# A change to a kernel

A Trainium2 kernel in Tile. Each change is traced through the code before it is run; then its result is given, and at the end why.

## The inputs

From the reference program:

~~~python
D_MODEL = 1024
BATCH = 1
SEQ = 2048
DEPTH = 1
DEC_BATCH = 1
DEC_SEQ = 32
PAST_LEN = 1024
CHUNK = 64
BAND_CHUNKS = 8
ATT_WINDOW = BAND_CHUNKS * CHUNK
A_HEADS = 8
A_HEAD_DIM = D_MODEL // 16
A_WIDTH = A_HEADS * A_HEAD_DIM
REL_MAX = 128
N_REL = (CHUNK - 1) + REL_MAX + 1
B_HEADS = 8
B_HEAD_DIM = D_MODEL // 16
B_WIDTH = B_HEADS * B_HEAD_DIM
B_QKV = 3 * B_WIDTH
CONV_W = 4
GDN_CHUNK = 64
SPLIT_SIZES = (A_WIDTH, A_WIDTH, A_WIDTH, A_WIDTH, B_QKV, B_WIDTH, B_HEADS, B_HEADS, D_MODEL, D_MODEL)
IN_DIM = 4 * A_WIDTH + B_QKV + B_WIDTH + 2 * B_HEADS + 2 * D_MODEL
ALPHA = (2 * DEPTH) ** 0.25
BETA = (8 * DEPTH) ** -0.25
LN_EPS = 1e-5
NORM_EPS = 1e-6
kernel_name = 'hybrid_chunkband_gdn_streaming_step'
~~~

The reference program's inputs, by name, type and shape:

~~~text
x_prompt: float32 [1, 2048, 1024]
x_sample: float32 [1, 32, 1024]
cache_attn_k: float32 [1, 1, 512, 8, 64]
cache_attn_v: float32 [1, 1, 512, 8, 64]
state_conv: float32 [1, 1, 3, 1536]
state_gdn: float32 [1, 1, 8, 64, 64]
ln0_g: float32 [1024]
ln0_b: float32 [1024]
w_in: float32 [1, 1024, 6160]
rel_bias: float32 [1, 8, 192]
conv_w: float32 [1, 4, 1536]
a_log: float32 [1, 8]
dt_bias: float32 [1, 8]
gdn_norm_w: float32 [1, 64]
w_branch_a: float32 [1, 512, 1024]
w_branch_b: float32 [1, 512, 1024]
w_out: float32 [1, 1024, 1024]
ln_g: float32 [1, 1024]
ln_b: float32 [1, 1024]
~~~

## The kernel

This version passes the check below. Parts that the changes do not touch are left out, as marked.

~~~python
import heapq
import math
from collections import deque
from contextlib import ExitStack
import concourse.bass as bass
import concourse.tile as tile
from concourse import mybir
from concourse._compat import with_exitstack
from concourse.masks import make_identity
F32 = mybir.dt.float32
F32R = mybir.dt.float32r
F16 = mybir.dt.float16
# ... lines 13 to 16 left out
PSUM = bass.MemoryType.PSUM
DRAM = bass.MemoryType.DRAM
P = 128
D = 1024
KD = D // P
SEQ = 2048
DEC = 32
T = SEQ + DEC
HALF = SEQ // 2
NH = 8
NP = NH // 2
HD = 64
CH = 64
BAND = 512
KEYS = BAND + P
NREL = 192
# ... lines 33 to 42 left out
NPAR, NSIDE = 4, 3
# ... lines 44 to 49 left out
for _p in range(1, NP):
    ORDER += [(_p, 0), (_p, 1), (_p, 2), (_p - 1, 3)] + [None] * FILL[_p]
ORDER += [(NP - 1, 3)]
# ... lines 53 to 62 left out
AB_BLOCKS = [[(0, 512, 0), (512, 512, 0)], [(0, 512, 0), (512, 512, 0), (HALF, DEC, 0)]]
HCOLS = [HALF, HALF + DEC]
HS = (slice(0, HD), slice(HD, P))
class Stream:
    def __init__(self, gen, clock):
        self.gen, self.clock, self.last = gen, clock, None
class Gate:
    def __init__(self, flow, n):
        self.flow, self.free, self.queue = flow, [0.0] * n, deque()
    def ask(self, s):
# ... lines 73 to 75 left out
        else:
            self.queue.append(s)
    def give(self):
        t = self.flow.cur.clock
        if self.queue:
            s = self.queue.popleft()
            s.clock = max(s.clock, t)
# ... lines 83 to 88 stand in the diff
    def ask(self, s):
        if self.at is None:
            self.queue.append(s)
        else:
            s.clock = max(s.clock, self.at)
            self.flow.push(s)
    def done(self):
        self.at = self.flow.cur.clock
# ... lines 97 to 100 left out
class Queue:
    def __init__(self, flow):
        self.items, self.count = deque(), Gate(flow, 0)
    def put(self, x):
        self.items.append(x)
        self.count.give()
    def get(self):
        yield self.count
        return self.items.popleft()
class Flow:
    def __init__(self):
        self.heap, self.n, self.busy = [], 0, {}
        self.cur = Stream(None, 0.0)
# ... lines 114 to 116 left out
    def start(self, gen, at=None):
        self.push(Stream(gen, self.cur.clock if at is None else at))
    def run(self, until=None):
        outer = self.cur
        while self.heap and (until is None or until.at is None):
            s = heapq.heappop(self.heap)[2]
            self.cur = s
# ... lines 124 to 127 left out
            if what is None:
# ... lines 129 to 134 left out
        outer.clock = max(outer.clock, self.cur.clock)
        self.cur = outer
        assert until is None or until.at is not None, "a stream waits for good"
    def spend(self, key, cost):
        s = self.cur
        if key == "PE":
            t = s.clock if s.last == key else s.clock + HOP_PE
        else:
            t = s.clock + (HOP_SAME if s.last == key else HOP)
        t = max(t, self.busy.get(key, 0.0)) + cost
        self.busy[key] = s.clock = t
        s.last = key
    def transfer(self, queue, size):
        start = max(self.cur.clock + 0.2, self.busy.get(queue, 0.0)) + 0.5
# ... lines 149 to 157 left out
class Engine:
    def __init__(self, flow, eng, key):
        self.flow, self.eng, self.key, self.table = flow, eng, key, False
    def price(self, name, a, k):
# ... lines 162 to 173 left out
        far = any(getattr(x, "space", None) == PSUM for x in ins + [out])
# ... lines 175 to 178 left out
        more = sum(not isinstance(k.get(x, 0.0), (int, float, type(None)))
                   for x in ("scale", "bias", "accum_out", "scalar1", "scalar2"))
        if self.key == "S":
# ... lines 182 to 185 left out
            return (0.05 if far else 0.093) + 0.093 * more + n / 1200.0
        fast = name in ("tensor_copy", "tensor_scalar") and not far
        return (0.125 if far else 0.068) + 0.06 * more * fast + n / (1920.0 if fast else 960.0)
# ... lines 189 to 197 left out
def trunk(ctx: ExitStack, tc: tile.TileContext, x_p, x_s, cache_k, cache_v, st_conv, st_gdn,
# ... lines 199 to 201 left out
    ctx.enter_context(tc.manual_schedule())
    flow = Flow()
    V = Engine(flow, nc.vector, "V")
    S = Engine(flow, nc.scalar, "S")
    G = Engine(flow, nc.gpsimd, "G")
    PE = Engine(flow, nc.tensor, "PE")
    nc.scalar.preload_act_table_set("exp_and_others")
    def dma(dst, src, eng=nc.sync):
        eng.dma_start(dst, src)
        n = 4
        for k in dst.shape:
            n *= k
        n = max(n, n // (4 * dst.shape[-1]) * 768)
# ... lines 215 to 229 stand in the diff
    gc_dram = dram.tile([NH, GCOLS], F32, name="gc_dram")
    ext_row = dram.tile([NH, 768], F32, name="ext_row")
    ext_dram = [dram.tile([P, 768], F32, name=f"ext_dram{h}") for h in range(NH)]
    kst_dram = [dram.tile([P, 2, BAND], F16, name=f"kst_d{p}") for p in range(NP)]
    v_dram = [dram.tile([P, BAND], F32, name=f"v_d{p}") for p in range(NP)]
# ... lines 235 to 243 left out
    state = const.tile([P, NP, HD], F32, name="state")
    state_s = const.tile([P, NP, HD], F32, name="state_s")
# ... lines 246 to 260 left out
    def power(out, sums):
        yield bank["b"]
        ps = pt("b")
        PE.matmul(ps[:, 0:1], tiny[:], sums, start=True, stop=True)
        yield
        V.tensor_scalar(out=out, in0=ps[:, 0:1], scalar1=1e-24, scalar2=None, op0=ALU.add)
# ... lines 267 to 270 left out
        V.tensor_scalar(out=out.bitcast(I32), in0=out.bitcast(I32), scalar1=0x7F800000, scalar2=None,
                        op0=ALU.bitwise_and)
    def norm_params(sp):
# ... lines 274 to 277 left out
        ps = pt("b")
# ... lines 279 to 284 left out
        V.scalar_tensor_tensor(out=top[:, 0], in0=ln0gT[:], scalar=-1.0, in1=ln0gT[:], op0=ALU.mult, op1=ALU.max)
        V.scalar_tensor_tensor(out=top[:, 1], in0=ln0bT[:], scalar=-1.0, in1=ln0bT[:], op0=ALU.mult, op1=ALU.max)
        V.scalar_tensor_tensor(out=top[:, 0], in0=top[:, 0], scalar=D ** 0.5, in1=top[:, 1], op0=ALU.mult, op1=ALU.add)
        V.tensor_tensor(out=top[:, 1], in0=top[:, 0], in1=top[:, 0], op=ALU.mult)
        V.tensor_reduce(out=h_scale[:, 0:1], in_=top[:, 1], axis=AX.X, op=ALU.add)
        yield
        yield from power(h_scale[:, 1:2], h_scale[:, 0:1])
        V.reciprocal(out=h_scale[:, 2:3], in_=h_scale[:, 1:2])
        V.tensor_scalar(out=ln0gT[:], in0=ln0gT[:], scalar1=h_scale[:, 1:2], scalar2=None, op0=ALU.mult)
        V.tensor_scalar(out=ln0bT[:], in0=ln0bT[:], scalar1=h_scale[:, 1:2], scalar2=None, op0=ALU.mult)
        scaled.done()
    def setup(sp):
# ... lines 297 to 304 left out
        for p in range(NP):
# ... lines 306 to 317 left out
        ps = pt("b")
# ... lines 319 to 322 left out
        V.tensor_scalar(out=gnw[:], in0=ps[:, 84:85], scalar1=0.5, scalar2=None, op0=ALU.mult)
        bank["b"].give()
        yield
        S.activation(out=nalog[:], in_=alog[:], func=AF.Exp)
        V.tensor_scalar(out=nalog[:], in0=nalog[:], scalar1=-1.0, scalar2=None, op0=ALU.mult)
    def setup2(sp):
        rr = sp.tile([NH, NREL], F32, name="rr")
        yield dma(rr[:], rel_rev)
# ... lines 331 to 350 left out
    def build_h(half, xpool, nx):
# ... lines 352 to 363 left out
        def one(b, t, rows):
# ... lines 365 to 370 left out
            st = xpool.tile([P, 2, 6], F32, tag="st", bufs=nx, name=f"st{gt}")
# ... lines 372 to 384 left out
            todo = [2, 2, 2]
# ... lines 386 to 444 left out
    class Job:
        def __init__(self, half, wid, src, evac=None, key=None, cols=P, blocks=None):
            self.wid = wid
            self.half, self.src, self.evac, self.cols, self.key, self.slots = half, src, evac, cols, key, ()
            self.end = self.two = False
            self.blocks = blocks or BLOCKS[half]
# ... lines 451 to 477 left out
        for _ in range(NRAW):
            yield raw_gate
        front_w.done()
    def divide():
        while True:
# ... lines 483 to 486 left out
            sc = w_scale[:, job.wid:job.wid + 1]
# ... lines 488 to 508 left out
    def multiply():
        while True:
            some, todo = [], [(0, 0)]
            while todo:
                bi, which = todo.pop(0)
                if which == len(some):
                    some.append((yield from q_w.get()))
                    job = some[which][0]
                    if which == 0:
                        todo = [(b, w) for b in range(len(job.blocks)) for w in range(1 + job.two)][1:]
# ... lines 519 to 524 left out
                job, wh, wl = some[which]
                c0, n, gcol = job.blocks[bi]
# ... lines 527 to 530 left out
                yield bank["pj"]
                ps = pt("pj")
# ... lines 533 to 540 left out
                for k in range(KD):
                    PE.matmul(ps[:, 0:n], wh[:, k], hl[:, k, :], start=False, stop=(k == KD - 1))
                    if k == KD - 1:
                        last = bi == len(job.blocks) - 1
                        if job.end and (bi == 0 or last):
                            h_free[0 if bi == 0 else 1].give()
                        if last:
# ... lines 548 to 550 left out
                if job.end and job.half == 1:
                    if last:
# ... lines 553 to 557 left out
    w_ready = {(br, k, c): mark() for br in range(2) for k in range(NP) for c in range(2)}
    w_ready.update({("o", k, c): mark() for k in range(KD) for c in range(2)})
    def split(hi, lo, wr, give, eng, t, m):
        yield t
        S.copy(out=hi, in_=wr)
# ... lines 563 to 567 left out
    def split_w(br, k, c, wr, t, give=None):
# ... lines 569 to 571 left out
    def claim_w(br):
# ... lines 573 to 579 left out
        ts = [pool.tile([P, NP, 512], F32R, tag=n, bufs=1, name=f"w{n}{br}") for n in names]
        wres[br] = [ts[0::2], ts[1::2]]
        claimed[br].done()
    def leave():
        for _ in range(2):
# ... lines 585 to 587 left out
    def carries():
        for src, dst in ((carry, nc_p), (carry_s, nc_s)):
            for q in range(3):
# ... lines 591 to 593 left out
                ps = pt("b")
# ... lines 595 to 602 left out
    def job_gate(half, br, f):
        def evac(bi, c0, n, gcol, ps):
# ... lines 605 to 607 left out
            bank["pj"].give()
            yield
            yield dma(sig_dram[br][f][:, gcol:gcol + n], t[:, 0:n])
            sig_slots.give()
        wid = 32 + 8 * br + f
        return Job(half, wid, [(0, w_in[wid])], evac)
# ... lines 614 to 619 stand in the diff
        done = mark()
        def chunked(ap):
            return ap.rearrange("p (c i) -> p c i", i=CH)
# ... lines 623 to 628 left out
        def diag(name, bufs):
            ts = []
            for i in range(bufs):
                t = bp.tile([P, 8, P], F32, name=f"{name}{i}")
                V.memset(t[:], 0.0)
                ts.append(t)
# ... lines 635 to 642 stand in the diff
        class Block:
            pass
        def block(p, b):
# ... lines 646 to 648 left out
            k.prep, k.side = mark(), mark()
            if p is None:
                k.nch = NP
                k.gcol, k.beta = col[:, 0, :, nch_all - 1], col[:, 1, :, nch_all - 1]
                k.negc = negc[:, :, nch_all - 1]
                k.state = [state_s[:, q, :] for q in range(NP)]
            else:
# ... lines 656 to 658 left out
                k.negc = negc[:, p, cs]
                k.state = [state[:, p, :]] * 8
            return k
        blocks = [[block(p, b) for b in range(2)] for p in range(NP)]
        sample = block(None, 0) if last else None
        order = [k for pair in blocks for k in pair]
        if last:
            order.append(sample)
            sample.qk = bp.tile([P, 2, NP * CH], F32, name="qk_s")
            sample.v = bp.tile([P, NP * CH], F32, name="v_s")
            sample.z = bp.tile([P, NP, DEC], F32, name="z_s")
            G.memset(sample.qk[:], 0.0)
            G.memset(sample.v[:], 0.0)
# ... lines 672 to 679 stand in the diff
            def decay(bi, c0, n):
                w = max(n, CH)
                ab = raw[:, c0:c0 + w] if bi < 2 else raw_s[:, 0:w]
                t1 = bp.tile([P, 512], F32, tag="ex", bufs=1, name="row1")[0:NH]
                t2 = bp.tile([P, 8, HD], F32, tag="e_in", bufs=1, name="row2")[0:NH].rearrange("p c i -> p (c i)")
                yield tail_slot
# ... lines 686 to 692 left out
                V.tensor_scalar(out=be, in0=be, scalar1=0.5, scalar2=0.5, op0=ALU.mult, op1=ALU.add)
# ... lines 694 to 698 left out
                V.scalar_tensor_tensor(out=t2[:, 0:n], in0=a, scalar=0.0, in1=t1[:, 0:n], op0=ALU.max, op1=ALU.add)
                V.tensor_scalar(out=t2[:, 0:n], in0=t2[:, 0:n], scalar1=nalog[:], scalar2=None, op0=ALU.mult)
                V.tensor_tensor_scan(out=ab[0:NH, 0:w], data0=reset[:, 0:w], data1=t2[:, 0:w], initial=0.0,
                                     op0=ALU.mult, op1=ALU.add)
                tail_slot.give()
# ... lines 704 to 707 left out
                cps = pt("b")[:, 0:nb * 40].rearrange("p (c r) -> p c r", r=40)
# ... lines 709 to 719 left out
                nv = negc[:, :, cb:cb + nb]
# ... lines 721 to 725 left out
            def evac(bi, c0, n, gcol, ps):
                nonlocal raw, raw_s
                if bi == 0:
                    raw = bp.tile([P, 32, 32], F32, tag="sys_p", bufs=2, name="ab")[:].rearrange("p j i -> p (j i)")
                    G.memset(raw[0:40, 0:HALF], 0.0)
                    if last:
# ... lines 732 to 737 left out
                V.scalar_tensor_tensor(out=ab[0:40], in0=ps[0:40, 0:n], scalar=inv[0:40], in1=ab[0:40], op0=ALU.mult,
                                       op1=ALU.add)
                bank["pj"].give()
                yield
                V.tensor_scalar(out=ab[0:NH], in0=ab[0:NH], scalar1=dtb[:], scalar2=None, op0=ALU.add)
                S.activation(out=ab[32:40], in_=ab[32:40], func=AF.Tanh, scale=0.5)
                yield
                decays.put(lambda: decay(bi, c0, n))
            return evac, ()
        def conv(raw, f, n, out):
# ... lines 748 to 750 left out
            for t in range(1, 4):
                V.scalar_tensor_tensor(out=acc[:, 0:n], in0=raw[:, t:t + n], scalar=cwT[:, f, t:t + 1],
                                       in1=acc[:, 0:n], op0=ALU.mult, op1=ALU.add)
# ... lines 754 to 757 left out
            V.scalar_tensor_tensor(out=out, in0=e[:, 0:n], scalar=1.0, in1=acc[:, 0:n], op0=ALU.add, op1=ALU.mult)
            yield
        def worker(todo):
            while True:
                f = yield from todo.get()
                yield from f()
        def job_conv(p, i):
            f = 4 * i + p
            raw = raw_s = None
            def begin():
# ... lines 768 to 770 left out
                if last:
                    raw_s = bp.tile([P, 3 + DEC], F32, tag="raw_s", bufs=2, name=f"raws{p}{i}")
                    G.tensor_copy(raw_s[:, 0:3], carry_s[:, f, :])
            def finish(b):
                k = blocks[p][b]
# ... lines 776 to 784 left out
                if b == 1:
                    G.tensor_copy(carry[:, f, :], raw[:, HALF:HALF + 3])
                    if last:
                        G.tensor_copy(carry_s[:, f, :], raw_s[:, DEC:DEC + 3])
                        cs = slice(p * CH, p * CH + DEC)
                        yield from conv(raw_s, f, DEC, sample.qk[:, i, cs] if i < 2 else sample.v[:, cs])
                        if p == NP - 1 and i:
                            (sample.qk_ready if i == 1 else sample.v_ready).done()
                    raw_slots.give()
            def evac(bi, c0, n, gcol, ps):
# ... lines 795 to 801 left out
                bank["pj"].give()
                yield
                if bi == 0:
                    todo.put(lambda: finish(0))
                elif bi == len(BLOCKS[half]) - 1:
                    todo.put(lambda: finish(1))
            return evac, (raw_slots,)
        def job_z(p):
            def evac(bi, c0, n, gcol, ps):
# ... lines 811 to 815 left out
                V.scalar_tensor_tensor(out=t[:, 0:m], in0=t[:, 0:m], scalar=1.0, in1=ps[:, 0:m],
                                       op0=ALU.add, op1=ALU.mult)
                if m < n:
                    V.scalar_tensor_tensor(out=sample.z[:, p, :], in0=t[:, m:n], scalar=1.0, in1=ps[:, m:n],
                                           op0=ALU.add, op1=ALU.mult)
                bank["pj"].give()
# ... lines 822 to 824 left out
                if bi == 0:
                    blocks[p][0].z_ready.done()
                elif bi == len(BLOCKS[half]) - 1:
                    blocks[p][1].z_ready.done()
                    if last and p == NP - 1:
                        sample.z_ready.done()
            return evac, ()
        def prep():
            yield decay_done
            for k in order:
                yield e_slot
                nch = k.nch
                n = nch * CH
                gcb = k.gcb = bp.tile([P, 512], F32, tag="gcb", bufs=1, name="gcb")
                g0 = half * HALF
                for h in range(2):
                    if k.p is None:
                        src = gc_dram[:].rearrange("(p h) t -> h p t", h=2)[h:h + 1, :, SEQ:SEQ + CH]
                        t = dma(chunked(gcb[HS[h], 0:n]), src.to_broadcast([HD, NP, CH]))
                    else:
                        c0 = g0 + k.b * 512
                        t = dma(gcb[HS[h], 0:n], gc_dram[2 * k.p + h:2 * k.p + h + 1, c0:c0 + n].to_broadcast([HD, n]))
                yield t
                e_in = k.e_in = bp.tile([P, 8, HD], F32, tag="e_in", bufs=1, name="e_in")
                V.tensor_tensor(out=e_in[:, 0:nch], in0=chunked(gcb[:, 0:n]), in1=bcast(k.gcol, nch), op=ALU.subtract)
                yield
                for h in range(2):
                    G.affine_select(out=hv(e_in, h)[:, 0:nch], in_=hv(e_in, h)[:, 0:nch],
                                    pattern=[[0, nch], [1, HD]], base=0, channel_multiplier=-1,
                                    compare_op=ALU.is_ge, fill=NEG)
# ... lines 855 to 861 stand in the diff
                S.activation(out=ex[:, 0:n], in_=gcb[:, 0:n], func=AF.Exp)
                S.activation(out=s_k, in_=s_k, func=AF.Exp)
                yield
                V.tensor_copy(s_l, chunked(ex[:, 0:n])[:, :, CH - 1])
                k.prep.done()
        def lengths(k, i, ss, ps, sq):
# ... lines 868 to 874 left out
            for h in range(2):
                V.tensor_scalar(out=hv(ss, h)[:, i, 0:nch], in0=sv[:, 0:nch, h], scalar1=0.25, scalar2=NORM_EPS,
                                op0=ALU.mult, op1=ALU.add)
# ... lines 878 to 881 left out
        def by_token(src, nch, put):
            m = nch // 2
            yield bank["b"]
            ps = pt("b")
# ... lines 886 to 893 left out
            bank["b"].give()
            yield
        def side(k, ss):
# ... lines 897 to 904 stand in the diff
                yield
            e_slot.give()
            swap = bp.tile([P, 2, 8], F32, tag="low", bufs=3, name="swap")
            for h in range(2):
                S.copy(out=swap[HS[1 - h], :, 0:nch], in_=k.sc[HS[h], 0:3:2, 0:nch])
            yield
            def scale(i, o, h):
                x = k.sc[HS[h], 2 * i, o:nch:2] if o == h else swap[HS[o], i, o:nch:2]
                return x.unsqueeze(2).to_broadcast([HD, nch // 2, HD])
            def put_k(o, h, v):
                V.tensor_tensor(out=k.kdb[HS[h], o:nch:2, HS[h]], in0=v, in1=scale(1, o, h), op=ALU.mult)
            def put_v(o, h, v):
                x = scale(0, o, h)
                if k.p is None:
                    V.tensor_tensor(out=k.v_t[HS[h], o:nch:2], in0=v, in1=x, op=ALU.mult)
                else:
# ... lines 921 to 928 stand in the diff
            bank["b"].give()
            if k.p is not None:
                qk_slots.give()
            G.tensor_tensor(out=k.rr[:, 0:nch], in0=ss[:, 0, 0:nch], in1=expo[:, 0, 0:nch], op=ALU.pow)
            yield k.v_ready
            yield from by_token(k.v, nch, put_v)
            if k.p is not None:
                v_slots.give()
            k.side.done()
        def local():
            for k in order:
                yield from system(k)
# ... lines 941 to 958 stand in the diff
            bank["b"].give()
            inv = bp.tile([P, 8], F32, tag="inv", bufs=2, name="inv")
            V.reciprocal(out=inv[:, 0:nch], in_=ss[:, 1, 0:nch])
# ... lines 962 to 965 left out
            for g0 in range(0, nch, 4):
                g1 = min(nch, g0 + 4)
                yield bank["b"]
                ps = pt("b")
                for c in range(g0, g1):
                    PE.matmul(ps[:, (c - g0) * P:(c - g0 + 1) * P], kb[:, c, :], qk[:, :, c * CH:(c + 1) * CH],
# ... lines 972 to 974 left out
                V.tensor_tensor(out=p_c[:, g0:g1], in0=pv[:, :, 1, :], in1=e_p[:, g0:g1], op=ALU.mult)
                yield
                for h in range(2):
                    V.tensor_tensor(out=qkb[HS[h], g0:g1, HS[h]], in0=hv(pv, h)[:, :, 0, :],
# ... lines 979 to 985 stand in the diff
            q_sys.put((k, t))
            flow.start(side(k, ss))
        def solve():
            while True:
                k, t = yield from q_sys.get()
                sys_p = bp.tile([P, 32, 32], F32, tag="sys_p", bufs=2, name="sys_p")
                sys_u = bp.tile([P, 8, 32], F32, tag="sys_u", bufs=2, name="sys_u")
                sys_t = bp.tile([P, 8, 32], F32, tag="sys_t", bufs=2, name="sys_t")
                G.memset(sys_u[:], 0.0)
# ... lines 995 to 1006 stand in the diff
                nr = j // 4 + 1
                w = 31 - j
                if nr == 1:
                    V.tensor_scalar(out=sys_t[:, 0, 0:w], in0=sys_p[:, j, j + 1:32], scalar1=sys_u[:, 0, j:j + 1],
                                    scalar2=None, op0=ALU.mult)
                else:
                    V.tensor_tensor(out=sys_t[:, 0:nr, 0:w], in0=sys_u[:, 0:nr, j:j + 1].to_broadcast([P, nr, w]),
                                    in1=sys_p[:, j:j + 1, j + 1:32].to_broadcast([P, nr, w]), op=ALU.mult)
                V.tensor_tensor(out=sys_u[:, 0:nr, j + 1:32], in0=sys_u[:, 0:nr, j + 1:32],
# ... lines 1016 to 1025 stand in the diff
            yield t
            tu_t = bp.tile([P, 8, 32], F32, tag="tu_t", bufs=1, name="tu_t")
            V.transpose(out=tu_t[:, 0:nch], in_=tu[:, 0:nch])
            for h in range(2):
                for b in range(2):
                    r0 = h * HD + b * 32
                    S.copy(out=ub[r0:r0 + 32, 0:nch, r0:r0 + 32], in_=tu[r0:r0 + 32, 0:nch])
# ... lines 1033 to 1035 left out
            for h in range(2):
                r0 = h * HD
                yield bank["ba"[h]]
                ps = pt("ba"[h])
                banks_.append(ps)
                for c in range(nch):
                    PE.matmul(ps[r0 + 32:r0 + 64, c * 32:(c + 1) * 32], p_c[r0:r0 + 32, c, 32:64], tu_t[r0:r0 + 32, c, :],
# ... lines 1043 to 1053 left out
                              tu[r0:r0 + 32, c, :], start=True, stop=True)
            yield
            for h in range(2):
                r0 = h * HD
# ... lines 1058 to 1104 stand in the diff
            n = nch * CH
            yield tail_slot
            sq = bp.tile([P, 512], F32, tag="po", bufs=2, name="sqo")
            S.activation(out=chunked(sq[:, 0:n]), in_=k.v_t[:, 0:nch], func=AF.Square)
# ... lines 1109 to 1111 left out
            V.tensor_reduce(out=m0, in_=chunked(sq[:, 0:n]), axis=AX.X, op=ALU.add)
            lens = k.rr[:, 0:nch]
            if k.p is not None:
# ... lines 1115 to 1120 left out
            V.tensor_scalar(out=m0, in0=m0, scalar1=1.0 / HD, scalar2=NORM_EPS, op0=ALU.mult, op1=ALU.add)
# ... lines 1122 to 1126 left out
            G.tensor_tensor(out=k.v_t[:, 0:nch], in0=k.v_t[:, 0:nch], in1=bcast(m2, nch), op=ALU.mult)
# ... lines 1128 to 1130 left out
            if k.p is None:
                gb = bp.tile([P, NP, DEC], F32, tag="gs", bufs=1, name="gs")
                for h in range(2):
                    yield bank["a"]
                    ps = pt("a")
                    for c in range(nch):
                        PE.matmul(ps[HS[h], c * CH:(c + 1) * CH], k.v_t[HS[h], c, :], ident[HS[h], HS[h]],
# ... lines 1138 to 1141 left out
                    for q in range(NP):
# ... lines 1143 to 1145 left out
            else:
# ... lines 1147 to 1151 left out
                ps = pt("a")
                for c in range(4):
                    PE.transpose(ps[:, c * P:(c + 1) * P], k.v_t[:, 2 * c:2 * c + 2, :].rearrange("p c d -> p (c d)"), ident[:])
# ... lines 1155 to 1160 left out
                                           scalar=gz[:], in1=zv, op0=ALU.mult, op1=ALU.mult)
                bank["a"].give()
                yield
# ... lines 1164 to 1186 stand in the diff
        KW = base + HALF
        done = mark()
        vf_slot, vt_slots, kst_slots, q_slots, z_slots, turn_slot = gate(1), gate(2), gate(2), gate(2), gate(1), gate(1)
        ro_slots, bias_slots, vs_slot, sample_slot = gate(2), [gate(2), gate(1)], gate(2), gate(1)
        last_block = len(BLOCKS[half]) - 1
        class Pair:
            pass
        low_q = []
        for i in range(2):
# ... lines 1196 to 1198 left out
            low_q.append(t)
        pairs = []
        for p in range(NP):
# ... lines 1202 to 1206 left out
            pairs.append(k)
        def biases():
            for k in pairs:
                k.bias = []
                for h in range(2):
                    yield bias_slots[h]
                    b = ap.tile([P, KEYS], F32, tag=f"bias{h}", bufs=2 - h, name=f"bias{k.p}{h}")
                    k.bias.append(b)
# ... lines 1215 to 1222 left out
        def rows_out(src, n, dst, p):
            for t in range(0, n, P):
                m = min(P, n - t)
                yield bank["b"]
                ps = pt("b")
# ... lines 1228 to 1230 left out
                S.copy(out=ro[:m], in_=ps[:m, 0:P])
# ... lines 1232 to 1235 left out
        def job_v(k):
            p = k.p
            vf = vt = t0 = None
            def begin():
# ... lines 1240 to 1242 left out
                t0 = dma(vf[:, 0:BAND], v_dram[p][:]) if last else 0.0
            def rest():
                if not last:
# ... lines 1246 to 1253 left out
                for t in range(0, KW // P, 4):
# ... lines 1255 to 1258 left out
                    ps = pt("b")
# ... lines 1260 to 1264 left out
                    S.copy(out=vt[:, t:t + 4, 0, :], in_=pv)
# ... lines 1266 to 1270 left out
                if last:
# ... lines 1272 to 1274 left out
                    ps = pt("b")
                    PE.transpose(ps[:DEC, 0:P], vf[:, KW:KW + DEC], ident[:])
                    k.v_s = ap.tile([DEC, P], F32, tag="v_s", bufs=2, name="v_s")
                    S.copy(out=k.v_s[:], in_=ps[:DEC, 0:P])
# ... lines 1279 to 1282 left out
            def evac(bi, c0, n, gcol, ps):
# ... lines 1284 to 1286 left out
                bank["pj"].give()
# ... lines 1288 to 1514 left out
        def sample(k):
# ... lines 1516 to 1599 left out
    def all_jobs():
        for half in range(2):
            for what in [None] * HEAD[half] + ["ab"] + ORDER:
                if what is None:
                    yield rest[half].pop(0)
                elif what == "ab":
                    yield Job(half, 48, [(0, w_ab[:, :, 0:NH]), (32, w_ab[:, :, NH:2 * NH])], key=(1, None, 0), cols=HD,
                              blocks=AB_BLOCKS[half])
# ... lines 1608 to 1618 left out
        ahead, half = [], None
# ... lines 1620 to 1637 left out
    def last_weights():
        x_t = []
        for _ in range(3):
            yield x_slots
            x_t.append(fp.tile([P, D], F32, tag="xt", bufs=3, name="wr")[:])
# ... lines 1643 to 1688 left out
        S.copy(out=ghi[:, p, 0:n], in_=glo[:, p, 0:n].bitcast(F32))
# ... lines 1690 to 1709 left out
    def order(b):
        todo = [(f, br) for f in range(KD) for br in range(2)]
# ... lines 1712 to 1714 left out
    def merge():
        yield jobs_done
        for b in range(NB):
# ... lines 1718 to 1747 left out
            for f, br in order(b):
# ... lines 1749 to 1767 left out
                def evac(f=f, sg=sg, ps=ps, t=t, parts=parts, both=both):
                    yield t
                    V.scalar_tensor_tensor(out=sg[:, 0:n], in0=sg[:, 0:n], scalar=1.0, in1=ps[:, 0:n],
                                           op0=ALU.add, op1=ALU.mult)
# ... lines 1772 to 1778 left out
            for t in (2, 0, 1) if n > FB else (0, 1):
# ... lines 1780 to 1783 left out
                for c in range(2):
                    cs = slice(c * 512, (c + 1) * 512)
                    name = ("pj", "b")[c]
                    yield bank[name]
                    ps = pt(name)
# ... lines 1789 to 1804 left out
    def sg_ahead():
        yield jobs_near
        for b in range(NB):
            n = FB if b < NB - 1 else FW
            for f, br in order(b):
# ... lines 1810 to 1815 left out
    class Rows:
# ... lines 1817 to 1824 left out
    def x_load(w, gt, rows):
        w.ready, w.half_done = mark(), mark()
        w.xt = xt = fp.tile([P, D], F32, tag="xt", bufs=3, name="xt")
        w.st = fp.tile([P, 2, 6], F32, tag="fst", bufs=3, name="fst")
        yield dma(xt[:rows], x_s if rows < P else x_p[gt * P:(gt + 1) * P, :])
        yield rows_ready
        V.tensor_scalar(out=xt[:rows], in0=xt[:rows], scalar1=mv[:rows, gt, 0:1],
                        scalar2=mv[:rows, gt, 1:2], op0=ALU.subtract, op1=ALU.mult)
# ... lines 1833 to 1836 left out
        eng.tensor_tensor(out=xt[:rows], in0=xt[:rows], in1=rowv["l0b"][:rows], op=ALU.add)
        w.ready.done()
    def finish(w, gt, rows, c, ps, end):
# ... lines 1840 to 1843 left out
        for part in parts:
            V.scalar_tensor_tensor(out=xt[:rows, cs], in0=part, scalar=0.5, in1=xt[:rows, cs],
                                   op0=ALU.mult, op1=ALU.add)
        bank[("pj", "b")[c]].give()
        yield
        V.bn_stats(out=w.st[:rows, c, :], in_=xt[:rows, cs])
# ... lines 1850 to 1855 left out
        V.bn_aggr(out=m2[:rows], in_=w.st[:rows])
        V.tensor_scalar(out=m2[:rows, 1:2], in0=m2[:rows, 1:2], scalar1=LN_EPS, scalar2=None, op0=ALU.add)
# ... lines 1858 to 1861 left out
        V.scalar_tensor_tensor(out=xt[:rows], in0=xt[:rows], scalar=m2[:rows, 0:1], in1=rowv["lng"][:rows],
                               op0=ALU.subtract, op1=ALU.mult)
        yield
        V.scalar_tensor_tensor(out=xt[:rows], in0=xt[:rows], scalar=m2[:rows, 1:2], in1=rowv["lnb"][:rows],
                               op0=ALU.mult, op1=ALU.add)
        yield
        yield dma(y_s if rows < P else y_p[gt * P:(gt + 1) * P, :], xt[:rows])
# ... lines 1869 to 1875 stand in the diff
        flow.start(setup(xp), 20.0)
        flow.start(setup2(xp), 30.0)
        flow.start(spread(), 100.0)
# ... lines 1879 to 1881 left out
    for half in range(2):
        stack, make, done = phase_b(half)
        enter(1, half, make)
        flow.run(done)
        stack.close()
        if half:
            wr_pool.append(ctx.enter_context(tc.tile_pool(name="wr0", bufs=1)))
            wr_open.done()
            gp = ctx.enter_context(tc.tile_pool(name="gp", bufs=1, reuse_waits="tile"))
            for gen in (load_g(), sg_ahead(), merge()):
                flow.start(gen)
        ap, stack, make, done = phase_a(half)
        enter(0, half, make)
        if half == 0:
            flow.start(build_h(1, ap, 4), flow.cur.clock + AHEAD)
        if half == 0:
            flow.run(done)
            flow.run(l_ready[1][8])
            stack.close()
        else:
            for p in range(NP):
                dma(ng_p[2 * p:2 * p + 2].rearrange("h k v -> (h k) v"), state[:, p, :])
                dma(ng_s[2 * p:2 * p + 2].rearrange("h k v -> (h k) v"), state_s[:, p, :])
            flow.start(carries(), flow.cur.clock + 20.0)
            flow.run(done)
            stack.close()
    fp = ctx.enter_context(tc.tile_pool(name="fp", bufs=1, reuse_waits="tile"))
# ... lines 1909 to 1912 left out
    fr = ctx.enter_context(tc.tile_pool(name="fr", bufs=1, side="right", reuse_waits="tile"))
# ... lines 1914 to 1920 left out
def kernel(**inputs):
# ... lines 1922 to 1926 left out
    a = {k: np.asarray(v) for k, v in inputs.items()}
# ... lines 1928 to 1940 left out
    arrays = {k: np.ascontiguousarray(v) for k, v in arrays.items()}
# ... lines 1942 to 1945 left out
    args = [nc.dram_tensor("in_" + k, v.shape, _mybir.dt.from_np(v.dtype), kind="ExternalInput").ap()
            for k, v in arrays.items()]
# ... lines 1948 to 1950 left out
    r = _run(nc, [{"in_" + k: v for k, v in arrays.items()}], core_ids=[0]).results[0]
    shapes = [(1, SEQ, D), (1, DEC, D), (1, 1, BAND, NH, HD), (1, 1, BAND, NH, HD), (1, 1, 3, 1536),
              (1, 1, NH, HD, HD), (1, 1, DEC, NH, HD), (1, 1, DEC, NH, HD), (1, 1, 3, 1536), (1, 1, NH, HD, HD)]
    return tuple(r["out_" + k].reshape(s) for (k, _), s in zip(outs, shapes))
~~~

## The check

Each version is built for the chip and then run in the instruction-level simulator with its race detector on. The run must end, and the outputs must be finite and agree with the reference within bounds. A version can fail by a data race, a semaphore race, a deadlock, NaN or inf, wrong values, a read of memory that it has not written, or a refusal by the build. The simulator fills memory that was never written with NaN and refuses most reads of bytes that still belong to an earlier tile. Tile gives a tile its slot at its first write; tiles of one tag take their slots in the order in which the code first writes them, while other ready work may be reordered; a deadlock over slots is found when the kernel is built.

## Change 1, to the kernel above

~~~diff
--- before.py
+++ after.py
@@ -83,6 +83,16 @@
             self.flow.push(s)
         else:
             self.free.append(t)
+class Places(Gate):
+    def __init__(self, flow, n):
+        super().__init__(flow, n)
+        self.numbers = deque(range(n))
+    def take(self):
+        yield self
+        return self.numbers.popleft()
+    def back(self, i):
+        self.numbers.append(i)
+        self.give()
 class Mark:
     def __init__(self, flow):
         self.flow, self.at, self.queue = flow, None, []
@@ -215,15 +225,22 @@
         return flow.transfer("SP" if eng is nc.sync else "S", n)
     def gate(n):
         return Gate(flow, n)
+    def places(n):
+        return Places(flow, n)
     def mark():
         return Mark(flow)
     const = ctx.enter_context(tc.tile_pool(name="const", bufs=1))
     psum = ctx.enter_context(tc.tile_pool(name="psum", bufs=1, space=PSUM))
     dram = ctx.enter_context(tc.tile_pool(name="dram", bufs=1, space=DRAM))
-    banks = {"pj": 2, "a": 3, "b": 2, "c": 1}
+    banks = {"pj": 2, "b": 2}
     bank = {k: gate(n) for k, n in banks.items()}
+    bank_pool = {k: psum for k in banks}
+    def open_banks(stack, name, **more):
+        pool = stack.enter_context(tc.tile_pool(name=name, bufs=1, space=PSUM, reuse_waits="tile"))
+        for k, n in more.items():
+            banks[k], bank[k], bank_pool[k] = n, gate(n), pool
     def pt(tag):
-        return psum.tile([P, 512], F32, tag=tag, bufs=banks[tag], name=tag)
+        return bank_pool[tag].tile([P, 512], F32, tag=tag, bufs=banks[tag], name=tag)
     g_dram = [dram.tile([NP, P, T], F32, name=f"g{b}") for b in range(2)]
     sig_dram = [[dram.tile([P, T], F32, name=f"sig{b}{f}") for f in range(KD)] for b in range(2)]
     z_dram = [dram.tile([P, SEQ], F32, name=f"z{p}") for p in range(NP)]
@@ -614,6 +631,7 @@
     rest = [[job_gate(half, br, f) for br in range(2) for f in range(KD)] for half in range(2)]
     def phase_b(half):
         stack = ExitStack()
+        open_banks(stack, f"psb{half}", a=2, x=2)
         bp = stack.enter_context(tc.tile_pool(name=f"bp{half}", bufs=1, reuse_waits="tile"))
         last = half == 1
         nch_all = HALF // CH + last
@@ -635,8 +653,9 @@
             return ts
         k_bd, qk_bd = (diag(n, NPAR) for n in ("k_bd", "qk_bd"))
         q_bd, kd_bd, u_bd = (diag(n, NSIDE) for n in ("q_bd", "kd_bd", "u_bd"))
-        pd = [dram.tile([32, 1024], F32, name=f"sol_p{half}{i}") for i in range(NSIDE)]
-        ud = [dram.tile([32, 1024], F32, name=f"sol_u{half}{i}") for i in range(NSIDE)]
+        pd = [dram.tile([32, 1024], F32, name=f"sol_p{half}{i}") for i in range(2 * NP)]
+        ud = [dram.tile([32, 1024], F32, name=f"sol_u{half}{i}") for i in range(2 * NP)]
+        p_cs, v_ts = ([bp.tile([P, 8, HD], F32, name=f"{x}{i}") for i in range(NSIDE)] for x in ("p_c", "v_t"))
         col = bp.tile([P, 2, NP, nch_all], F32, name="col")
         negc = bp.tile([P, NP, nch_all], F32, name="negc")
         decay_done = mark()
@@ -672,8 +691,8 @@
         for n, k in enumerate(order):
             k.n = n
         raw_slots, qk_slots, v_slots = gate(2), gate(NQK), gate(2)
-        par_slots, side_slots, u_slots = gate(NPAR), gate(NSIDE), gate(NSIDE)
-        e_slot, tail_slot, p_slots, vt_slots = gate(1), gate(2), gate(NSIDE), gate(NSIDE)
+        par_slots, side_slots, u_slots, p_slots, vt_slots = (places(n) for n in (NPAR, NSIDE, NSIDE, NSIDE, NSIDE))
+        e_slot, tail_slot = gate(1), gate(2)
         todo, decays, q_sys = Queue(flow), Queue(flow), Queue(flow)
         def job_ab():
             raw = raw_s = None
@@ -855,7 +874,7 @@
                 yield
                 S.activation(out=e_in[:, 0:nch], in_=e_in[:, 0:nch], func=AF.Exp)
                 yield
-                k.sc = bp.tile([P, 4, 8], F32, tag="sc", bufs=7, name="sc")
+                k.sc = bp.tile([P, 4, 8], F32, tag="sc", bufs=9, name="sc")
                 s_k, s_l = (k.sc[:, i, 0:nch] for i in (2, 3))
                 V.tensor_tensor(out=s_k, in0=chunked(gcb[:, 0:n])[:, :, CH - 1], in1=k.gcol, op=ALU.subtract)
                 ex = k.ex = bp.tile([P, 512], F32, tag="ex", bufs=1, name="ex")
@@ -897,8 +916,8 @@
             nch = k.nch
             n = nch * CH
             G.tensor_tensor(out=k.sc[:, 0, 0:nch], in0=ss[:, 1, 0:nch], in1=expo[:, 1, 0:nch], op=ALU.pow)
-            yield side_slots
-            k.qb, k.kdb = q_bd[k.n % NSIDE], kd_bd[k.n % NSIDE]
+            k.sn = yield from side_slots.take()
+            k.qb, k.kdb = q_bd[k.sn], kd_bd[k.sn]
             for h in range(2):
                 V.tensor_tensor(out=bdv(k.qb, h, nch), in0=chunked(hv(k.qk, h)[:, 0, 0:n]),
                                 in1=chunked(hv(k.ex, h)[:, 0:n]), op=ALU.mult)
@@ -921,8 +940,8 @@
                     V.tensor_tensor(out=by_halves(k.v_t[HS[h]], 1)[:, :, o::2], in0=by_halves(v, 0),
                                     in1=by_halves(x, 0), op=ALU.mult)
             yield from by_token(k.qk[:, 1, :], nch, put_k)
-            yield vt_slots
-            k.v_t = bp.tile([P, 8, HD], F32, tag="v_t", bufs=NSIDE, name="v_t")
+            k.vn = yield from vt_slots.take()
+            k.v_t = v_ts[k.vn]
             yield bank["b"]
             ps = pt("b")
             yield from lengths(k, 0, ss, ps, k.v_t)
@@ -941,18 +960,18 @@
         def system(k):
             nch = k.nch
             n = nch * CH
-            yield par_slots
+            k.par = yield from par_slots.take()
             yield k.qk_ready
             yield k.prep
-            yield p_slots
-            kb, qkb = k.kb, k.qkb = k_bd[k.n % NPAR], qk_bd[k.n % NPAR]
-            p_c = k.p_c = bp.tile([P, 8, HD], F32, tag="p_c", bufs=NSIDE, name="p_c")
+            k.pn = yield from p_slots.take()
+            kb, qkb = k.kb, k.qkb = k_bd[k.par], qk_bd[k.par]
+            p_c = k.p_c = p_cs[k.pn]
             qk, e_in, sc = k.qk, k.e_in, k.sc
             s_p = sc[:, 1, 0:nch]
             for h in range(2):
                 (S.copy if h else V.tensor_copy)(out=bdv(kb, h, nch), in_=chunked(hv(qk, h)[:, 1, 0:n]))
-            ss = bp.tile([P, 2, 8], F32, tag="ss", bufs=6, name="ss")
-            k.rr = bp.tile([P, 8], F32, tag="rr", bufs=7, name="rr")
+            ss = bp.tile([P, 2, 8], F32, tag="ss", bufs=9, name="ss")
+            k.rr = bp.tile([P, 8], F32, tag="rr", bufs=9, name="rr")
             yield bank["b"]
             ps = pt("b")
             yield from lengths(k, 1, ss, ps, p_c)
@@ -979,7 +998,7 @@
                                     in1=hv(e_in, h)[:, g0:g1], op=ALU.mult)
                 bank["b"].give()
                 yield
-            dv = pd[k.n % NSIDE][:].rearrange("(c k) (j i) -> k j c i", k=4, i=32)
+            dv = pd[k.n % (2 * NP)][:].rearrange("(c k) (j i) -> k j c i", k=4, i=32)
             for q in range(4):
                 b = q % 2
                 t = dma(dv[q][:, 0:nch], p_c[q * 32:q * 32 + 32, 0:nch, b * 32:b * 32 + 32])
@@ -995,12 +1014,12 @@
                 for g in range(4):
                     G.memset(sys_u[g * 32:(g + 1) * 32].rearrange("p r i -> p (r i)")[:, g::36], 1.0)
                 yield t
-                p0 = pd[k.n % NSIDE][:]
+                p0 = pd[k.n % (2 * NP)][:]
                 yield dma(sys_p[:].rearrange("p j i -> p (j i)"),
                           bass.AP(p0.tensor, p0.offset, [[0, 4], [1024, 32], [1, 1024]]))
                 yield from substitute(sys_p, sys_u, sys_t)
                 for g in range(4):
-                    t = dma(ud[k.n % NSIDE][:].rearrange("s (r g i) -> g s r i", g=4, i=32)[g], sys_u[g * 32:(g + 1) * 32])
+                    t = dma(ud[k.n % (2 * NP)][:].rearrange("s (r g i) -> g s r i", g=4, i=32)[g], sys_u[g * 32:(g + 1) * 32])
                 flow.start(inverse(k, t))
         def substitute(sys_p, sys_u, sys_t):
             for j in range(31):
@@ -1016,10 +1035,10 @@
                                 in1=sys_t[:, 0:nr, 0:w], op=ALU.subtract)
                 yield
         def inverse(k, t):
-            yield u_slots
-            k.ub = u_bd[k.n % NSIDE]
+            k.un = yield from u_slots.take()
+            k.ub = u_bd[k.un]
             nch, ub, p_c = k.nch, k.ub, k.p_c
-            u0 = ud[k.n % NSIDE][:]
+            u0 = ud[k.n % (2 * NP)][:]
             yield t
             tu = bp.tile([P, 8, 32], F32, tag="tu", bufs=1, name="tu")
             t = dma(tu[:, 0:nch], bass.AP(u0.tensor, u0.offset, [[32, P], [4096, nch], [1, 32]]))
@@ -1058,47 +1077,40 @@
                 S.copy(out=ub[r0:r0 + 32, 0:nch, r0 + 32:r0 + 64],
                        in_=banks_[h][r0:r0 + 32, 256:256 + nch * 32].rearrange("p (c i) -> p c i", i=32))
                 bank["ba"[h]].give()
-            p_slots.give()
+            p_slots.back(k.pn)
             yield k.side
             k.ready.done()
-        def chain():
-            for k in order:
+        x_banks = places(2)
+        xb = [pt("x") for _ in range(2)]
+        left = [len(order)]
+        def chain(some):
+            for k in some:
                 yield k.ready
+                xn = yield from x_banks.take()
                 sc, v_t = k.sc, k.v_t
                 for c in range(k.nch):
                     st = k.state[c]
                     vc = v_t[:, c if k.p is None else c % 4 * 2 + c // 4, :]
-                    yield bank["a"]
-                    xs = pt("a")
-                    PE.matmul(xs[:, 0:HD], k.kb[:, c, :], st, start=True, stop=True)
-                    yield bank["a"]
-                    os_ = pt("a")
-                    PE.matmul(os_[:, 0:HD], k.qb[:, c, :], st, start=True, stop=False)
-                    flow.cur.last = None
-                    r = bp.tile([P, HD], F32, tag="r", bufs=2, name="r")
-                    V.scalar_tensor_tensor(out=r[:], in0=xs[:, 0:HD], scalar=k.negc[:, c:c + 1],
-                                           in1=vc, op0=ALU.mult, op1=ALU.add)
-                    bank["a"].give()
-                    yield bank["a"]
-                    ys = pt("a")
-                    PE.matmul(ys[:, 0:HD], k.ub[:, c, :], r[:], start=True, stop=True)
-                    yield
-                    vn = bp.tile([P, HD], F32, tag="vn", bufs=2, name="vn")
-                    V.tensor_scalar(out=vn[:], in0=ys[:, 0:HD], scalar1=sc[:, 1, c:c + 1], scalar2=None, op0=ALU.mult)
-                    bank["a"].give()
-                    yield
-                    yield bank["c"]
-                    ds_ = pt("c")
-                    PE.matmul(ds_[:, 0:HD], k.kdb[:, c, :], vn[:], start=True, stop=True)
-                    PE.matmul(os_[:, 0:HD], k.qkb[:, c, :], vn[:], start=False, stop=True)
-                    V.scalar_tensor_tensor(out=st, in0=st, scalar=sc[:, 3, c:c + 1], in1=ds_[:, 0:HD],
-                                           op0=ALU.mult, op1=ALU.add)
-                    bank["c"].give()
-                    S.copy(out=vc, in_=os_[:, 0:HD])
-                    bank["a"].give()
-                    yield
-                for g in (par_slots, side_slots, u_slots):
-                    g.give()
+                    xs, os_, ys, ds_ = (xb[xn][:, (c % 2 * 4 + i) * HD:(c % 2 * 4 + i + 1) * HD] for i in range(4))
+                    PE.matmul(xs, k.kb[:, c, :], st, start=True, stop=True)
+                    r = bp.tile([P, HD], F32, tag=f"r{xn}", bufs=2, name="r")
+                    V.scalar_tensor_tensor(out=r[:], in0=xs, scalar=k.negc[:, c:c + 1], in1=vc, op0=ALU.mult, op1=ALU.add)
+                    yield
+                    PE.matmul(ys, k.ub[:, c, :], r[:], start=True, stop=True)
+                    yield
+                    vn = bp.tile([P, HD], F32, tag=f"vn{xn}", bufs=2, name="vn")
+                    V.tensor_scalar(out=vn[:], in0=ys, scalar1=sc[:, 1, c:c + 1], scalar2=None, op0=ALU.mult)
+                    yield
+                    PE.matmul(ds_, k.kdb[:, c, :], vn[:], start=True, stop=True)
+                    PE.matmul(os_, k.qb[:, c, :], st, start=True, stop=False)
+                    PE.matmul(os_, k.qkb[:, c, :], vn[:], start=False, stop=True)
+                    V.scalar_tensor_tensor(out=st, in0=st, scalar=sc[:, 3, c:c + 1], in1=ds_, op0=ALU.mult, op1=ALU.add)
+                    S.copy(out=vc, in_=os_)
+                    yield
+                x_banks.back(xn)
+                par_slots.back(k.par)
+                side_slots.back(k.sn)
+                u_slots.back(k.un)
                 flow.start(tail(k))
         def tail(k):
             nch = k.nch
@@ -1164,23 +1176,27 @@
                 for i in range(2):
                     t = dma(g_dram[1][k.p][:, cs[i]].rearrange("(h e) t -> e h t", h=2), gb[HS[i]])
                 yield t
-            vt_slots.give()
+            vt_slots.back(k.vn)
             if k.p is None:
                 yield
                 for q in range(NP):
                     dma(g_dram[1][q][:, SEQ:T], gb[:, q, :])
             tail_slot.give()
-            if k is order[-1]:
+            left[0] -= 1
+            if not left[0]:
                 done.done()
         def make(p, i):
             if p is None:
                 return job_ab()
             return job_conv(p, i) if i < 3 else job_z(p)
-        for g in (worker(todo), worker(decays), prep(), local(), solve(), solve(), chain()):
+        for g in (worker(todo), worker(decays), prep(), local(), solve(), solve()):
             flow.start(g)
+        for some in blocks + ([[sample]] if last else []):
+            flow.start(chain(some))
         return stack, make, done
     def phase_a(half):
         stack = ExitStack()
+        open_banks(ctx if half else stack, f"psa{half}", a=3, c=1)
         ap = stack.enter_context(tc.tile_pool(name=f"ap{half}", bufs=1, reuse_waits="tile"))
         last = half == 1
         base = BAND if last else 0
@@ -1869,7 +1885,9 @@
         x_slots.give()
         if end:
             all_done.done()
-    with tc.tile_pool(name="x0", bufs=1, reuse_waits="tile") as xp:
+    with ExitStack() as stack0:
+        open_banks(stack0, "ps0", a=3)
+        xp = stack0.enter_context(tc.tile_pool(name="x0", bufs=1, reuse_waits="tile"))
         flow.start(norm_params(xp))
         flow.start(build_h(0, xp, 8))
         flow.start(fetch(marked()), 2.0)
~~~

### Trace

1. Inventory, in diff order.
- New `Places(Gate)`: a gate that also hands out numbers.
- `banks` keeps pj 2 and b 2. `open_banks` adds a PSUM pool per phase and replaces `bank[k]` and `bank_pool[k]`.
- phase_b gets a=2, x=2. `pd`/`ud` grow to 8 DRAM tiles each. `p_cs`/`v_ts` become fixed SBUF tiles, 3 each. Five gates become places.
- Tag `sc` goes 7→9, `ss` 6→9, `rr` 7→9.
- `k_bd`, `qk_bd`, `q_bd`, `kd_bd`, `u_bd` are indexed by granted number.
- `chain` runs per pair, with four 64-column slices of an x bank, and tags `r{xn}`, `vn{xn}`. `left` counts tails.
- phase_a opens a=3, c=1, on `ctx` for half 1. The start phase opens a=3.

2. PSUM count. Start: 2+2+3=7. phase_b: 2+2+2+2=8. phase_a: 2+2+3+1=8. Each `[P, 512]` F32 tile is one 2 KiB bank, and the Trainium skill's PSUM page gives 8. Would two phases coexist? `stack.close()` follows `flow.run(done)` before `phase_a(half)`, and psa0 closes before `phase_b(1)`. psa1 is on `ctx` and nothing phased opens after it. The count stays at 8.

3. Does a stream keep an old `a` gate across a switch? The printed users of `a` in phase_b are `inverse` and `tail`. `done` now needs `left[0]` at 0, and it starts at 8 (half 0) or 9 (half 1), so every tail has ended. A tail follows its chain, which needs `k.ready`, set after `bank["ba"[h]].give()`. No `a` bank is held at the close. Whether `spread` or hidden lines use `a` over the first switch is not printed. `merge` and `sg_ahead` are only pushed before `phase_a(1)` and run after its pool opens.

4. Places. With n=3, `numbers` = 0,1,2. `take` yields the gate, then pops. `back` appends before `give`, so each grant has a number. If a waiter is resumed late, another stream still needs its own grant, so grants never exceed numbers. The body of `Flow.run` is partly unseen, but `Queue.get` already does `yield self.count`, the same form. Legal.

5. Can a number be returned early?
- `k.par` covers `kb` and `qkb`, whose last reads are in the chunk loop before `par_slots.back(k.par)`. `k.sn` covers `qb`, `kdb`: same place. `k.un` covers `ub`: same.
- `k.pn` covers `p_c`: the last matmuls on it are in `inverse`, before `p_slots.back(k.pn)`.
- - `k.vn` covers `v_t`: the tail reads it, and `back` follows those reads.

The fixed tiles also get their dependencies tracked per access, so an overwrite emitted later waits for the reads emitted earlier.

6. DRAM scratch and the sample block. `solve` reads all of `pd[...]` (32 rows of 1024), but the sample writes only `dv[q][:, 0:nch]` with nch=4: rows 0 to 15. Are rows 16 to 31 NaN? The sample has n=8, 8 % 8 = 0, so it uses `pd[0]`, which n=0 filled with nch=8 in this same half. q runs over all four k, so n=0 covers 8·4=32 rows. n=0's write is emitted before n=8's by `local`'s order. Rows 16 to 31 therefore hold finite old data. `ud` is written in full from `sys_u` (4 groups g over r=8) and only nch chunks are read. Had the list been 9 long, the tile would be new; it is 8.

7. Fixed `p_c`/`v_t` for the sample: `0:nch` is what `dv`, the square, `chunked(sq[:, 0:n])` and the tail use. `lengths` writes its square scratch there first, as it did in the tagged tile. All three tiles of each kind are filled by earlier blocks in any case.

8. Chain arithmetic. `(c % 2 * 4 + i) * HD`: c=0 gives columns 0–255, c=1 gives 256–511, c=7 gives 256–511. Width is 64 each, so the maximum is 512.
- Accumulation: `os_` start=True is directly followed by `os_` start=False on PE, with no yield between. The Trainium skill's PSUM page says a first matmul clears bits over the whole bank, not data. Is `ds_` harmed by `os_`'s start? Its data stays; it is a single closed group. Likewise `xs` and `ys` of the next chunk start after the `os_` group is closed.
- The first write of each slice is a full 128-row start=True matmul, before any read.

9. Bank conflict. PE writes `ys` in the bank where V has just read `xs`; V reads `ds_` while S reads `os_`; the next chunk's `xs` is written while S may still be copying `os_`. The skill says any two engines in one bank and quadrant collide, different columns included. All slices come from one tile of one bank, and the bank tracker orders same-bank pairs of two engines within a tensor, so these serialize. The two live chains hold different `xn`, hence different tiles.

10. State order. `qb @ st` moved after the `vn` step, but still precedes `V.scalar_tensor_tensor(out=st...)`. Thus `os_` uses the old state, and the st write waits on the PE read. Each pair writes only `state[:, p, :]`; block 0 then block 1 run in one stream. The sample uses `state_s`. No cross-chain dependence exists. `vc` is overwritten by S after V read it for `r`, through `ys` and `vn`.

11. Operand rules: `r` takes `xs` from PSUM, and `vc` and scalar from SBUF: one PSUM tensor. `st` takes `ds_` from PSUM and `st` from SBUF. Legal.

12. Tags out of order. Chains may now overlap, so `k.sc` of n=0 and n=2 can outlive each other. At most 9 blocks exist and `sc`, `ss`, `rr` have 9 slots, so none is recycled inside a phase. `r{xn}`/`vn{xn}` are used by one holder at a time with 2 slots; `r` is dead after the `ys` matmul.

13. Gate deadlock. A chain takes an x bank only after `k.ready`, then needs nothing more until `x_banks.back`. Block (0,1) waits for no bank while (0,0) runs. Could three u slots go to blocks whose predecessor lacks one? It needs the first block of a pair to fall behind three later ones; `q_sys` is FIFO with two equal-cost solvers, so that is unlikely. `par_slots` and `p_slots` are asked in `local`'s order. The inverse holds `b` while asking for `a` (2 banks). The printed tail holds `a` and does not ask for `b` there; lines 1109–1126 are unseen. Any stall would be an assert at build.

14. Space. Growth: `r`, `vn` 4×256=1024 B, `sc` 256, `ss` 192, `rr` 64: about 1.5 KB plus padding. `p_c` and `v_t` are unchanged in size. The total cannot be formed.

15. Weighing. No certain fault follows. The riskiest new access is the shared x bank with `os_`'s two-matmul group; adjacent PE lines close the group, and same-tensor bank tracking closes the collisions. Next is the sample's half-written `pd`, closed by `k.n % (2 * NP)` mapping to 0. What remains is unseen space, an unseen user of `a` at a switch, and slot cycles. The forecast is a pass.

Verdict before the run: it passes the check (chance of passing: 79 in 100).

### Result

The version passed the check. It also gave the right result on a Trainium2 chip.

## Why change 1 passed

A near version produced NaN or inf:

~~~text
NonfiniteError: sol_p18_10241 has 65536 nan elements, 50%
~~~

From that version to this one:

~~~diff
--- before.py
+++ after.py
@@ -654,6 +654,6 @@
         k_bd, qk_bd = (diag(n, NPAR) for n in ("k_bd", "qk_bd"))
         q_bd, kd_bd, u_bd = (diag(n, NSIDE) for n in ("q_bd", "kd_bd", "u_bd"))
-        pd = [dram.tile([32, 1024], F32, name=f"sol_p{half}{i}") for i in range(2 * NP + last)]
-        ud = [dram.tile([32, 1024], F32, name=f"sol_u{half}{i}") for i in range(2 * NP + last)]
+        pd = [dram.tile([32, 1024], F32, name=f"sol_p{half}{i}") for i in range(2 * NP)]
+        ud = [dram.tile([32, 1024], F32, name=f"sol_u{half}{i}") for i in range(2 * NP)]
         p_cs, v_ts = ([bp.tile([P, 8, HD], F32, name=f"{x}{i}") for i in range(NSIDE)] for x in ("p_c", "v_t"))
         col = bp.tile([P, 2, NP, nch_all], F32, name="col")
@@ -999,5 +999,5 @@
                 bank["b"].give()
                 yield
-            dv = pd[k.n][:].rearrange("(c k) (j i) -> k j c i", k=4, i=32)
+            dv = pd[k.n % (2 * NP)][:].rearrange("(c k) (j i) -> k j c i", k=4, i=32)
             for q in range(4):
                 b = q % 2
@@ -1015,10 +1015,10 @@
                     G.memset(sys_u[g * 32:(g + 1) * 32].rearrange("p r i -> p (r i)")[:, g::36], 1.0)
                 yield t
-                p0 = pd[k.n][:]
+                p0 = pd[k.n % (2 * NP)][:]
                 yield dma(sys_p[:].rearrange("p j i -> p (j i)"),
                           bass.AP(p0.tensor, p0.offset, [[0, 4], [1024, 32], [1, 1024]]))
                 yield from substitute(sys_p, sys_u, sys_t)
                 for g in range(4):
-                    t = dma(ud[k.n][:].rearrange("s (r g i) -> g s r i", g=4, i=32)[g], sys_u[g * 32:(g + 1) * 32])
+                    t = dma(ud[k.n % (2 * NP)][:].rearrange("s (r g i) -> g s r i", g=4, i=32)[g], sys_u[g * 32:(g + 1) * 32])
                 flow.start(inverse(k, t))
         def substitute(sys_p, sys_u, sys_t):
@@ -1039,5 +1039,5 @@
             k.ub = u_bd[k.un]
             nch, ub, p_c = k.nch, k.ub, k.p_c
-            u0 = ud[k.n][:]
+            u0 = ud[k.n % (2 * NP)][:]
             yield t
             tu = bp.tile([P, 8, 32], F32, tag="tu", bufs=1, name="tu")
~~~

The weak place is the sample block of half 1. It has `nch` 4, so `dv[q][:, 0:nch]` fills rows 0 to 15 of its scratch tile, while `solve` loads all 32 rows through `[[0, 4], [1024, 32], [1, 1024]]`. The index `k.n % (2 * NP)` keeps this right: for the sample 8 % 8 = 0, so it reuses `pd[0]` of the same half. Block 0 wrote all 8·4 = 32 rows there, and `local` issues that write first. Rows 16 to 31 hold old finite numbers. They occupy separate partitions in `substitute`, and `inverse` reads only `[4096, nch]`, rows 0 to 15 of `ud[0]`, so they never reach a result.

The near version had `2 * NP + last` tiles and `pd[k.n]`. Its message names `sol_p18`, half 1, index 8, a tile only the sample writes. The load covers 4·32·1024 = 131072 elements; the 16 unwritten rows, repeated four times, are 4·16·1024 = 65536, the 50% reported. The old `k.n % NSIDE` was protected alike: 8 % 3 = 2, a tile full blocks had filled. The rule, unwritten memory is NaN, comes from the stated check; the message confirms it.

The trace in hindsight. The forecast was right. Step 6 decided it: it traced the half-written `pd`, found `pd[0]` filled by n=0, and said that with a list of nine "the tile would be new", which is the near version's fault. The pass settles the doubts on unseen space, a hidden user of `a` at a pool switch, and a stall over places or banks. Step 7 on `lengths`, step 13 on equal-cost solvers and the order of asking, and step 3 on `spread` rested on left-out lines or a guess. Step 6 left out whether block 0's reads of `pd[0]` and `ud[0]` are issued before the sample's writes; the right result answers that for this schedule.

To carry over. When a change alters how many scratch tiles exist or how blocks map to them, check for each block that writes less than is read back which earlier block filled the rest of that same tile, and that the leftover rows feed no result.
